# A change to a kernel

A Trainium2 kernel in raw Bass. Each change is traced through the code before it is run; then its result is given, and at the end why.

## The inputs

From the reference program:

~~~python
D_MODEL = 1024
BATCH = 1
SEQ = 128
DEPTH = 1
DEC_BATCH = 1
DEC_SEQ = 512
PAST_LEN = 256
GRID_W = 64
D_MIX = D_MODEL
D_RWKV = D_MIX // 2
D_CONV = D_MIX - D_RWKV
HEAD_DIM = 64
N_RWKV_HEADS = D_RWKV // HEAD_DIM
CONV_WIDTH = 31
LORA_W = 64
LORA_A = 64
LORA_G = 128
N_GROUPS = 4
N_EXP_PER_GROUP = 8
N_EXPERTS = N_GROUPS * N_EXP_PER_GROUP
TOP_K = 2
D_EXPERT = 256
N_MOD = 6
RMS_EPS = 1e-6
LN_EPS = 1e-5
GN_EPS = 64e-5
SHIFT_COLS = 3 * D_RWKV + LORA_W + LORA_A
IN_COLS = SHIFT_COLS + LORA_G + 2 * D_CONV
kernel_name = 'hymba_rwkv7_conformer_hmoe_diffusion_step'
~~~

The reference program's inputs, by name, type and shape:

~~~text
x_prompt: float32 [1, 128, 1024]
x_sample: float32 [1, 512, 1024]
state_rwkv: float32 [1, 1, 2, 8, 64, 64]
c: float32 [1, 1024]
c_ctx: float32 [1024]
ada_w: float32 [1, 1024, 6144]
ada_b: float32 [1, 6144]
norm1_g: float32 [1, 1024]
w_in: float32 [1, 1024, 2816]
tshift_mu: float32 [1, 2, 1664]
decay_w0: float32 [1, 2, 512]
decay_lora_b: float32 [1, 2, 64, 512]
iclr_a0: float32 [1, 2, 512]
iclr_lora_b: float32 [1, 2, 64, 512]
key_k: float32 [1, 2, 512]
key_a: float32 [1, 2, 512]
bonus_r_k: float32 [1, 2, 8, 64]
gate_lora_b: float32 [1, 128, 512]
gn_g: float32 [1, 512]
gn_b: float32 [1, 512]
conv_dw_w: float32 [1, 31, 512]
conv_dw_b: float32 [1, 512]
conv_ln_g: float32 [1, 512]
conv_ln_b: float32 [1, 512]
w_out: float32 [1, 1024, 1024]
norm2_g: float32 [1, 1024]
router_group_w: float32 [1, 1024, 4]
router_group_b: float32 [1, 4]
router_expert_w: float32 [1, 1024, 32]
router_expert_b: float32 [1, 32]
expert_w_gate: float32 [1, 32, 1024, 256]
expert_w_up: float32 [1, 32, 1024, 256]
expert_w_down: float32 [1, 32, 256, 1024]
final_norm_g: float32 [1024]
~~~

## The kernel

This version passes the check below. Parts that the changes do not touch are left out, as marked.

~~~python
from contextlib import ExitStack
import concourse.bass as bass
from concourse import mybir
F32 = mybir.dt.float32
I32 = mybir.dt.int32
U32 = mybir.dt.uint32
ALU = mybir.AluOpType
ACT = mybir.ActivationFunctionType
AX_X = mybir.AxisListType.X
P = 128
D = 1024
KD = D // P
TP, TS = 128, 512
T = TP + TS
TILES = T // P
# ... lines 16 to 57 left out
CONSTS = [("ident", 128), ("headones", 128), ("ones", 128), ("gmask", 128), ("scanmask", 512),
          ("before", 128), ("expiota", 32), ("lanes", 8), ("ovi", 24), ("sel", 2),
          ("lane_row", 128), ("slot_row", NSLOT), ("rank_rows", 96), ("key_row", 32), ("key_col", 1), ("group_of", 32),
          ("lane_at", 128)]
COFF = {}
# ... lines 63 to 66 left out
NLATE = COFF["lane_at"]
# ... lines 68 to 83 left out
class Chain:
    def __init__(self, eng, sem):
        self.eng, self.sem, self.n = eng, sem, 0
    def __call__(self, ins):
        self.n += 1
        ins.then_inc(self.sem, 1)
        self.eng.wait_ge(self.sem, self.n)
    def announce(self, ins, sem, n):
        ins.then_inc(sem, 1)
        self.eng.wait_ge(sem, n)
def build(nc, ins, consts, pos, outs):
    ctx = ExitStack()
    with ctx:
        def sem(name):
            return ctx.enter_context(nc.semaphore(name))
# ... lines 99 to 180 left out
        xt = rege.take(TILES, D)
        regf = Region(unit_at, unit_end)
        adaw = regf.take(NADA, KD * 512)
        adaw3 = view(zbase + 3 * PAIRS * ZT, KD * 512)
        adatmp = regf.take(2, 512)
        post = [rege.take(D // 2) for _ in range(TILES - 1)]
        post_same = rege.take(D // 2)
        gbuf = view(chain_at, T)
        sqr = view(chain_at, D)
        rows = view(chain_at + 2 * D, 4, P)
        parrow, convrow, crow, cgate = (rows[:, n, :] for n in range(4))
        regt = Region(wbase, wbase + 2 * D)
        adab, modblk = regt.take(2, 512), regt.take(2, 512)
        condP = view(set1_end, KD, 32)
        regh = Region(set1_at, set1_end)
        hT = regh.take(KD, T)
        wring = regh.take(NWIN, KD, P)
        modrows = dram("modrows", [2, 6 * D])
        gsigd = dram("gate_sigmoids", [P, T])
        s_const, s_rows, s_lora = sem("constants_landed"), sem("rows_landed"), sem("lora_landed")
        s_adaw = [sem(f"ada_block_landed{b}") for b in range(NADA + 1)]
        s_adab = [sem(f"ada_bias_landed{b}") for b in range(2)]
        s_win = s_egu = [sem(f"w_in_or_gate_up_landed{b}") for b in range(NWIN)]
        EGU_FROM = [16 * len(range(b, 22, NWIN)) for b in range(NWIN)]
        s_xt = s_fin_in = [sem(f"tokens_then_expert_rows_landed{b}") for b in range(TILES)]
# ... lines 206 to 212 stand in the diff
        s_modblk = sem("mod_block_ready")
        s_modT = sem("mod_partials_joined")
        s_adatmp = sem("ada_partials_taken")
        s_modcol = sem("mod_columns_ready")
        s_posadd = sem("position_added")
        s_std, s_xn = sem("row_scale_ready"), sem("tokens_normed")
        s_xT = sem("tokens_transposed")
        s_hTa, s_hTd = sem("hT_low_taken_then_modulated"), sem("hT_high_taken_then_modulated")
        s_zmm = sem("z_tile_summed")
        s_zeva, s_zevd = sem("z_tile_taken_by_scalar"), sem("z_tile_taken_by_vector")
        s_pads = sem("pads_zeroed")
        block = ctx.enter_context(nc.Block())
        def tok_src(i):
            return ins["x_prompt"][0] if i == 0 else ins["x_sample"][0, (i - 1) * P:i * P, :]
        ZTILES = [("cb", 18), ("ca", 14), ("cb", 19), ("ca", 15), ("lora", 12), ("cb", 20), ("ca", 16), ("gate", 13),
                  ("cb", 21), ("ca", 17), ("rkv", 0), ("rkv", 1), ("rkv", 4), ("rkv", 5), ("rkv", 8), ("rkv", 9),
                  ("rkv", 2), ("rkv", 3), ("rkv", 6), ("rkv", 7), ("rkv", 10), ("rkv", 11)]
        NZ = len(ZTILES)
        ZDONE = {tile: n + 1 for n, (_, tile) in enumerate(ZTILES)}
        HALF = T // 2
        FIRST_BLOCKS = (0, 2, 1, 3)
        def ada_buffer(m):
            if m == NADA:
                return NADA, adaw3, 16
            b = m if m < NADA else (m - NADA - 1) % NADA
            return b, adaw[:, b], 16 * (1 + (m - 1) // NADA if m > NADA else 1)
        def ada_load(m):
# ... lines 240 to 243 left out
            sp.dma_start(w, ins["ada_w"][FIRST_BLOCKS[m] if m < 4 else m]).then_inc(s_adaw[b], 16)
            if m >= 4:
# ... lines 246 to 249 left out
                sp.dma_start(adab[0:2, m % 2],
                             ins["ada_b"][0:1, m * 512:(m + 1) * 512].broadcast_to([2, 512])).then_inc(s_adab[m % 2], 16)
        def win_tile(n):
            nc.sync.dma_start(wring[:, n % NWIN].rearrange("p k c -> p (k c)"), ins["w_in"][ZTILES[n][1]]
                              ).then_inc(s_win[n % NWIN], 16)
        def sp_front():
            sp = nc.sync
            sp.dma_start(cst, consts[:, 0:NKEEP]).then_inc(s_const, 16)
            sp.dma_start(crow[0:8, :], ins["c_ctx"].rearrange("(k p) -> k p", p=P)).then_inc(s_xt[0], 16)
            sp.dma_start(crow[8:16, :], ins["c"][0].rearrange("(k p) -> k p", p=P)).then_inc(s_xt[0], 16)
# ... lines 260 to 272 left out
            sp.dma_start(lorab[0:64], ins["decay_lora_b"][0].rearrange("o l c -> l o c")).then_inc(s_lora, 16)
            sp.dma_start(lorab[64:128], ins["iclr_lora_b"][0].rearrange("o l c -> l o c")).then_inc(s_lora, 16)
# ... lines 275 to 308 left out
        def act_front():
            act, chain = nc.scalar, Chain(nc.scalar, a_self)
            at = 0
            for name, src in [("tshift_mu", "o (a b) -> (o a) b"), ("decay_w0", "o (a b) -> (o a) b"),
# ... lines 313 to 315 left out
                a = ins[name][0]
# ... lines 317 to 327 left out
            act.dma_start(convrow[0:CW * 4, :], ins["conv_dw_w"][0].rearrange("t (j p) -> (t j) p", p=P)
                          ).then_inc(s_rows, 16)
            def square_sum(i):
                act.wait_ge(s_xt[i], XT_FRONT[i])
# ... lines 332 to 343 left out
            act.wait_ge(s_xt[0], XT_FRONT[0])
            chain.announce(nc.scalar.activation(cgate[0:16, :], crow[0:16, :], ACT.Exp, scale=-1.0), s_silu, 1)
# ... lines 346 to 397 left out
        def dve_front():
# ... lines 399 to 409 left out
            def position(i):
                dve.wait_ge(s_xt[i], XT_FRONT[i])
# ... lines 412 to 427 left out
            dve.wait_ge(s_silu, 1)
            chain(nc.vector.tensor_scalar(cgate[0:16, :], cgate[0:16, :], 1.0, None, ALU.add))
            chain(nc.vector.reciprocal(cgate[0:16, :], cgate[0:16, :]))
            chain.announce(nc.vector.tensor_tensor(crow[0:16, :], crow[0:16, :], cgate[0:16, :], ALU.mult), s_silu, 2)
# ... lines 432 to 446 left out
            for part in range(2):
# ... lines 448 to 451 left out
                bias = [par[:, PAR["ab"] + 8 * m + 4 * part:PAR["ab"] + 8 * m + 4 * part + 4].unsqueeze(2).broadcast_to([P, 4, 2])
# ... lines 453 to 455 left out
                chain.announce(nc.vector.scalar_tensor_tensor(into[1], into[1], 1.0,
                                                              n1g[:, ks].unsqueeze(2).broadcast_to([P, 4, 2]),
# ... lines 458 to 471 left out
        def pool_front():
            nc.gpsimd.wait_ge(s_adamm, 4)
            for a in range(8):
                nc.gpsimd.dma_start(SL[0:64, a].rearrange("v (h k) -> v h k", h=2),
                                    ins["state_rwkv"][0, 0, a // 4, 2 * (a % 4):2 * (a % 4) + 2].rearrange("h v k -> v h k")
                                    ).then_inc(s_sl, 16)
            for i in range(8):
                nc.gpsimd.wait_ge(s_modblk, i + 1)
                nc.gpsimd.dma_start(modrows[:, (4 + i) * 512:(5 + i) * 512], modblk[0:2, i % 2]
# ... lines 481 to 524 left out
        def pe_front():
            pe = nc.tensor
            pe.wait_ge(s_const, 16)
            at = NPAR + CW * 4
            pe.wait_ge(s_silu, 2)
# ... lines 530 to 694 left out
        def sp_mix():
            sp = nc.sync
            for ev, u, i in order("sp") + [("final", NU - 1, 0)]:
# ... lines 698 to 703 left out
                elif ev == "zst":
                    sp.wait_ge(s_zeva, u + 1)
                    sp.wait_ge(s_zevd, u + 1)
                    sp.dma_start(gsigd, gbuf).then_inc(s_gst, 16)
# ... lines 708 to 739 left out
                elif ev == "final":
                    for use in ("la0", "la1"):
                        wait_read(sp, u, use)
                    sp.wait_ge(s_gst, 16)
                    sp.dma_start(gateb, ins["gate_lora_b"][0]).then_inc(s_gateb, 16)
                    sp.dma_start(gsig, gsigd).then_inc(s_gateb, 16)
                    for c in range(2):
                        sp.dma_start(mrow[16 * c:16 * c + 16], modrows[c, 3 * D:5 * D].rearrange("(a p) -> a p", p=P)
                                     ).then_inc(s_rw, 16)
                    sp.dma_start(mrow[32:40], ins["norm2_g"][0].rearrange("(a p) -> a p", p=P)).then_inc(s_rw, 16)
                    sp.dma_start(rw_[:, :, 0:4], ins["router_group_w"][0].rearrange("(k p) n -> p k n", p=P)
                                 ).then_inc(s_rw, 16)
                    sp.dma_start(rw_[:, :, 4:36], ins["router_expert_w"][0].rearrange("(k p) n -> p k n", p=P)
                                 ).then_inc(s_rw, 16)
                    sp.dma_start(rb[:, 0:4], ins["router_group_b"].broadcast_to([P, 4])).then_inc(s_rw, 16)
                    sp.dma_start(rb[:, 4:36], ins["router_expert_b"].broadcast_to([P, 32])).then_inc(s_rw, 16)
# ... lines 756 to 758 left out
                    sp.dma_start(wout, ins["w_out"][0].rearrange("(k p) n -> p k n", p=P)).then_inc(s_wout, 16)
# ... lines 760 to 912 left out
        def dve_mix(chain, events):
# ... lines 914 to 916 left out
            for ev, u, i in events:
# ... lines 918 to 1032 left out
                elif ev.startswith("gram"):
                    for q in (2 * int(ev[4:]), 2 * int(ev[4:]) + 1):
                        wait_filled(dve, u, f"g{q}")
                        chain.announce(nc.vector.tensor_tensor(
                            GM[b][:, GC * (q % 2) + 4 * (q // 2):GC * (q % 2) + 4 * (q // 2) + 4, :], psum[BANK[f"g{q}"]][:, :].rearrange("p (n c) -> p n c", c=P),
                            const("gmask").unsqueeze(1).broadcast_to([P, 4, P]), ALU.mult),
# ... lines 1039 to 1072 left out
                elif ev.startswith("inv") and ev[3:].isdigit():
# ... lines 1074 to 1081 left out
                    for t in range(cuts[part], cuts[part + 1], -1):
                        w = [P, t, 16 - t]
                        tmp = WTMP[:, 0:t, t:16]
                        chain(nc.vector.tensor_tensor(tmp, UL[:, 0:t, t:t + 1].broadcast_to(w),
                                                      WI[:, t:t + 1, t:16].broadcast_to(w), ALU.mult))
# ... lines 1087 to 1089 left out
                elif ev == "st":
                    g, n = step_at(u, 0), len(chunks(u, 0))
                    if u == 0:
                        dve.wait_ge(s_gst, 16)
# ... lines 1094 to 1111 left out
                elif ev == "S":
# ... lines 1113 to 1116 left out
                    new, pc = ST[:, (i + 1) % 2, 0:n], PC[b][:, i::steps(u)].unsqueeze(2).broadcast_to([P, n, C])
# ... lines 1118 to 1314 left out
        NB = 6
# ... lines 1316 to 1328 left out
        late = regp.take(NLATE - NKEEP)
        after_late = regp.at
        x2_all, sh2b = regp.take(TILES, D), regp.take(2, D)
        x2 = [x2_all[:, (i - 1) % TILES] for i in range(TILES)]
# ... lines 1333 to 1343 left out
        h2 = regs.take(D)
# ... lines 1345 to 1355 left out
        h2d, x2d = dram("tokens_for_experts", [T, D]), dram("residual_rows", [T, D])
# ... lines 1357 to 1365 left out
        s_wo, s_x2, s_h2, s_h2st = (sem(n) for n in (
# ... lines 1367 to 1377 left out
        def sp_out():
            sp = nc.sync
            sp.wait_ge(s_placest, 16 * (TILES - 1))
            sp.wait_ge(s_Y, step_at(NU - 2, steps(NU - 2) - 1) + 1)
            experts_load(range(len(FIXED_EXPERTS) - 1))
            sp.wait_ge(s_gvar, 5)
            for i in range(1, TILES):
                sp.dma_start(x2[i], placed[(i - 1) * P:i * P, :]).then_inc(s_x2in, 16)
            sp.wait_ge(s_Y, step_at(NU - 1, 2))
            for c in (1, 0):
                sp.dma_start(g1b[:, c], modrows[c:c + 1, 2 * D:3 * D].broadcast_to([P, D])).then_inc(s_x2in, 16)
            sp.wait_ge(s_cn, 4)
            for c in (1, 0):
                sp.dma_start(gain2[:, c], modrows[c:c + 1, 4 * D:5 * D].broadcast_to([P, D])).then_inc(s_modb, 16)
            sp.wait_ge(s_mixa, 1)
            sp.dma_start(x2[0], tok_src(0)).then_inc(s_modb, 16)
            sp.dma_start(h2, ins["norm2_g"].broadcast_to([P, D])).then_inc(s_modb, 16)
            sp.wait_ge(s_mixa, PAIRS)
            for c in (1, 0):
                sp.dma_start(sh2b[:, c], modrows[c:c + 1, 3 * D:4 * D].broadcast_to([P, D])).then_inc(s_modb, 16)
            sp.dma_start(late, consts[:, NKEEP:NLATE]).then_inc(s_modb, 16)
            sp.wait_ge(s_s0, 2)
            for a in range(8):
                sp.dma_start(outs["new_state"][0, 0, a // 4, 2 * (a % 4):2 * (a % 4) + 2].rearrange("h v k -> v h k"),
                             SL[0:64, a].rearrange("v (h k) -> v h k", h=2)).then_inc(s_outst, 16)
# ... lines 1403 to 1413 stand in the diff
            sp = nc.sync
            if t < NB:
                return
            if LOADS[t - NB] == "overflow":
                sp.wait_ge(s_gu, OVAT + 1)
            elif part < 2:
                sp.wait_ge(s_gu, LAST_USE[LOADS[t - NB]] + 1)
            else:
                sp.wait_ge(s_edown, LAST_USE[LOADS[t - NB]] + 1)
        def experts_load(turns):
            sp = nc.sync
            number = {}
            for parts in ((0, 1), (2,)):
                for t in turns:
                    k, b = LOADS[t], ebuf[t % NB]
                    buffer_free(t, parts[0])
                    if t < len(FIXED_EXPERTS):
                        number[t] = FIXED_EXPERTS[k - FIXED]
                    elif t not in number:
                        number[t] = sp.value_load(eid[0:1, k:k + 1].bitcast(I32), min_val=0, max_val=NEXP - 1)
                    for m in parts:
                        name = ("expert_w_gate", "expert_w_up", "expert_w_down")[m]
                        sp.dma_start(view(b + 2048 * m, 2048), ins[name][0, bass.ds(number[t], 1)].rearrange(
                            "o (p c) f -> p (o c f)", p=P)).then_inc((s_egu, s_edw)[m == 2][t % NB], 16)
        def load_groups():
# ... lines 1439 to 1451 left out
        def pe_out():
# ... lines 1453 to 1530 left out
            def turn(q):
                i = WTILES[q]
                for h, taken in ((0, s_xTa), (1, s_xTd)):
# ... lines 1534 to 1538 left out
                    for k in range(4):
                        mm = nc.tensor.transpose(psum[4 + h][:, k * P:(k + 1) * P],
                                                 x2[i][:, (4 * h + k) * P:(4 * h + k + 1) * P], ident)
# ... lines 1542 to 1555 left out
            for q, i in enumerate(WTILES):
                if i == 0:
                    pe.wait_ge(s_mixa, 5)
                for n in range(2):
# ... lines 1560 to 1571 left out
                    mm.then_inc(s_wo, 1)
# ... lines 1573 to 1586 left out
        def dve_out(chain):
# ... lines 1588 to 1643 left out
            chain.announce(nc.vector.scalar_tensor_tensor(
                gcol, mcol[:, 0:32].rearrange("p (c m k) -> p c m k", m=2, k=KD)[:, :, 1], 1.0,
                mcol[:, 32:40].unsqueeze(1).broadcast_to([P, 2, KD]), ALU.add, ALU.mult), s_rwtaken, 1)
# ... lines 1647 to 1661 left out
                    if j < PAIRS - 1:
                        chain(ins_)
                chain.announce(ins_, s_mixa, 5)
            yp = ysum[:, :, 0:TP]
            dve.wait_ge(s_gmean, 6)
            chain.announce(nc.vector.scalar_tensor_tensor(yp, psum[4][:, :].rearrange("p (j t) -> p j t", t=TP),
                                                          -1.0 / 64, yp, ALU.mult, ALU.add), s_gd, 9)
            dve.wait_ge(s_x2in, 16 * (TILES + 1))
            def taken(q):
                dve.wait_ge(s_xt2, 2 * q + 2)
                if q:
                    dve.wait_ge(s_lg, q)
                chain.announce(nc.vector.tensor_copy(xT[:, 4:8], psum[5][:, :].rearrange("p (k t) -> p k t", t=P)),
                             s_xTd, q + 1)
            def residual(q, n):
                i = WTILES[q]
                if q == 0 and n == 0:
                    prompt_scaled()
                o = slice(n * 512, n * 512 + 512)
                dve.wait_ge(s_wo, 2 * q + n + 1)
                chain(nc.vector.tensor_tensor(xtmp[:, o], psum[2 * ((q + 1) % 2) + n][:, :], g1b[:, int(i > 0), o], ALU.mult))
                chain.announce(nc.vector.tensor_tensor(x2[i][:, o], x2[i][:, o], xtmp[:, o], ALU.add), s_x2, 2 * q + n + 1)
            def row_scale(q):
                i = WTILES[q]
                dve.wait_ge(s_std, TILES + q + 1)
# ... lines 1687 to 1693 stand in the diff
                                                            ALU.mult, ALU.add), s_h2, q + 1)
            def top_two(q):
                i = WTILES[q]
                im, im4 = const("expiota"), const("expiota")[:, 0:4]
                gate, group, first, second = (low4[:, n:n + 1] for n in range(4))
                dve.wait_ge(s_lg, q + 1)
                chain(nc.vector.scalar_tensor_tensor(lg, psum[6 + q % 2][:, 36 * i:36 * i + 36], small[:, 16 + i:17 + i],
                                                     lgc[:, int(i > 0)], ALU.mult, ALU.add))
                chain(nc.vector.tensor_reduce(gate, lg[:, 0:4], AX_X, ALU.max))
                chain(nc.vector.scalar_tensor_tensor(cand[:, 0:4], lg[:, 0:4], gate, im4, ALU.is_ge, ALU.mult))
                chain(nc.vector.tensor_reduce(group, cand[:, 0:4], AX_X, ALU.min))
                chain(nc.vector.tensor_scalar(gexp[:, i], lg[:, 0:4], gate, None, ALU.subtract))
                chain(nc.vector.tensor_scalar(sel, const("group_of"), group, -1e30, ALU.not_equal, ALU.mult))
                chain(nc.vector.tensor_tensor(sel, sel, lg[:, 4:36], ALU.add))
                chain(nc.vector.max(top8, sel))
                for k, low_ in ((0, first), (1, second)):
                    if k:
                        chain(nc.vector.scalar_tensor_tensor(sel, oh[:, 0, i], -1e30, sel, ALU.mult, ALU.add))
                    chain(nc.vector.scalar_tensor_tensor(cand, sel, top8[:, k:k + 1], im, ALU.is_ge, ALU.mult))
                    chain(nc.vector.tensor_reduce(low_, cand, AX_X, ALU.min))
                    chain(nc.vector.tensor_scalar(oh[:, k, i], im, low_, None, ALU.is_equal))
                chain(nc.vector.tensor_tensor(both[:, i], oh[:, 0, i], oh[:, 1, i], ALU.add))
                after = total if q == TILES - 1 else before_[:, WTILES[q + 1]]
                chain.announce(nc.vector.tensor_tensor(after, before_[:, i], both[:, i], ALU.add), s_oh, q + 1)
                chain.announce(nc.vector.tensor_tensor(t3[:, i:i + 1], top8[:, 1:2], top8[:, 0:1], ALU.subtract), s_mx, q + 1)
# ... lines 1719 to 1727 left out
            for c in range(2):
                chain(nc.vector.tensor_tensor(rwg[:, c].rearrange("p (k e) -> p k e", e=36), rw_,
                                              gcol[:, c].unsqueeze(2).broadcast_to([P, KD, 36]), ALU.mult))
# ... lines 1731 to 1734 left out
            for c in range(2):
                chain(nc.vector.scalar_tensor_tensor(gain2[:, c], gain2[:, c], 1.0, h2, ALU.add, ALU.mult))
            expert_input(0)
            for q in range(TILES - 2):
# ... lines 1739 to 1741 left out
                if q == 0:
                    dve.wait_ge(s_rwsum, 3)
                    chain.announce(nc.vector.tensor_tensor(
                        lgc, psum[6][:, LBC:LBC + 72].rearrange("p (c e) -> p c e", e=36),
                        rb.unsqueeze(1).broadcast_to([P, 2, 36]), ALU.add), s_rwtaken, 3)
# ... lines 1747 to 1759 left out
        def act_out(chain):
# ... lines 1761 to 1782 left out
            act_mix(chain, [("final", LAST, 0)])
            for j in range(4):
                act.wait_ge(s_cn, j + 1)
                g, b_ = PAR["clg"] + j, PAR["clb"] + j
                chain.announce(nc.scalar.activation(conv[:, j], conv[:, j], ACT.Silu, bias=par[:, b_:b_ + 1],
                                                  scale=par[:, g:g + 1]), s_mixc, j + 1)
            act.wait_ge(s_gd, 9)
            chain.announce(nc.scalar.activation(sq_p, ysum[:, :, 0:TP], ACT.Square), s_gsq, 9)
            def taken(q):
                act.wait_ge(s_xt2, 2 * q + 1)
                if q:
                    act.wait_ge(s_lg, q)
                chain.announce(nc.scalar.activation(xT[:, 0:4], psum[4][:, :].rearrange("p (k t) -> p k t", t=P),
                                                  ACT.Copy), s_xTa, q + 1)
            for q, i in enumerate(WTILES):
                if q == 0:
                    nc.scalar.preload_act_table_set("natural_log_exp_and_others")
                    act.wait_ge(s_gv, 6)
                    chain(nc.scalar.activation(rstd_p, rstd_p, ACT.Ln))
                    chain.announce(nc.scalar.activation(rstd_p, rstd_p, ACT.Exp, scale=-0.5), s_gstd, 6)
                if q:
                    taken(q - 1)
                if q == TILES - 1:
                    taken(q)
                act.wait_ge(s_x2, 2 * q + 2)
                chain(nc.scalar.activation(xsq, x2[i], ACT.Square, scale=D ** -0.5, accum_out=small[:, i:i + 1]))
# ... lines 1809 to 1819 stand in the diff
                                       routing.take(3, 32))
        kc, rank, vec = routing.take(1), routing.take(1), routing.take(3)
        vrow = routing.take(3, 32)
        nti, ntf, ob, back = routing.take(32), routing.take(33), routing.take(32), routing.take(32)
        isov, slot = routing.take(TILES, 32), routing.take(TILES, 32)
        pick = routing.take(2, TILES, 32)
        where, lane_tile = routing.take(2, 2 * TILES), routing.take(2, 2 * TILES)
        t1, t2 = routing.take(TILES), routing.take(TILES)
        vals = routing.take(NLANE, 3)
        lane_hot = routing.take(NLANE, P)
        tile_hot = routing.take(NLANE, NSLOT)
        tile_val = routing.take(NLANE, 3, NSLOT)
        inc, ova, ovc, oint = routing.take(32), routing.take(32), routing.take(32), routing.take(2)
        rows0 = routing.take(1)
        lane_at = routing.take(P)
        past, less, stride_less = pick[:, 0], pick[:, 1], ova
        PAIR0 = slice(FIXED_EXPERTS[1], FIXED_EXPERTS[2] + 1, FIXED_EXPERTS[2] - FIXED_EXPERTS[1])
        NG = 4
        regm = Region(zbase, wbase)
        xe, xeT = regm.take(NG, D), regm.take(2, KD, P)
        hid, hidT = regm.take(2, 256), regm.take(2, 2, P)
        eo = regm.take(3, D)
        rtab = regm.take(5)
        last_at, last_hot = regm.take(1), regm.take(TILES, P)
        gain_step, gain_first = regm.take(D), view(ebuf[NB - 1] - D, D)
        assert after_late <= ebuf[NB - 1] - D
# ... lines 1846 to 1853 left out
        x2e, fgain = rege.take(TILES, D), rege.take(D)
# ... lines 1855 to 1879 left out
        s_fg, s_xf, s_fout = sem("final_gains_landed"), sem("final_sum_ready"), sem("final_ready")
        from concourse.bass import IndirectOffsetOnAxis as At
        def dve_route(chain):
# ... lines 1883 to 1893 left out
            chain(nc.vector.tensor_tensor(prod[e_], onehot[e_].unsqueeze(1).broadcast_to(v3),
                                          const("rank_rows")[e_].rearrange("p (v e) -> p v e", e=32), ALU.mult))
            chain(nc.vector.tensor_reduce(vec[e_], prod[e_], AX_X, ALU.add))
            chain.announce(nc.vector.tensor_tensor(diag[e_], ident[e_, e_].unsqueeze(1).broadcast_to(v3),
                                                   vec[e_].unsqueeze(2).broadcast_to(v3), ALU.mult), s_pos, 2)
# ... lines 1899 to 1906 left out
            chain(nc.vector.tensor_tensor(pick0, oh[:, :, :, PAIR0],
                                          lane0.unsqueeze(1).broadcast_to([P, 2, TILES, 2]), ALU.mult))
            chain(nc.vector.tensor_reduce(mark0.rearrange("p (k i) -> p k i", i=TILES), pick0, AX_X, ALU.add))
            chain(nc.vector.tensor_scalar(mark0, mark0, -1.0, None, ALU.add))
            dve.wait_ge(s_const, 32)
            for k in range(2):
                at, sl = slice(k * TILES, (k + 1) * TILES), [P, TILES, P]
                chain.announce(nc.vector.tensor_tensor(lane_hot[:, at], lane_at.unsqueeze(1).broadcast_to(sl),
                                                       mark0[:, at].unsqueeze(2).broadcast_to(sl), ALU.is_equal),
# ... lines 1916 to 1931 left out
            chain(nc.vector.tensor_tensor(past, in_expert, room.unsqueeze(1).broadcast_to(B5), ALU.subtract))
            chain(nc.vector.scalar_tensor_tensor(tail, past, float(-TAIL), is_hot.unsqueeze(1).broadcast_to(B5),
                                                 ALU.is_ge, ALU.mult))
            chain(nc.vector.scalar_tensor_tensor(less, tail, float(more), stride_less.unsqueeze(1).broadcast_to(B5),
# ... lines 1936 to 1939 left out
            chain(nc.vector.tensor_tensor(slot, past, base.unsqueeze(1).broadcast_to(B5), ALU.add))
            chain(nc.vector.scalar_tensor_tensor(isov, past, 0.0, back.unsqueeze(1).broadcast_to(B5), ALU.is_ge, ALU.mult))
# ... lines 1942 to 1945 left out
            chain(nc.vector.tensor_tensor(pick, oh, slot.unsqueeze(1).broadcast_to(four), ALU.mult))
# ... lines 1947 to 1957 left out
            for k in range(2):
                at = slice(k * TILES, (k + 1) * TILES)
                sl, st, sv = [P, TILES, P], [P, TILES, NSLOT], [P, TILES, 3, NSLOT]
                chain(nc.vector.tensor_tensor(lane_hot[:, at], lane_at.unsqueeze(1).broadcast_to(sl),
                                              lane_tile[:, 0, at].unsqueeze(2).broadcast_to(sl), ALU.is_equal))
                chain(nc.vector.tensor_tensor(tile_hot[:, at], const("slot_row").unsqueeze(1).broadcast_to(st),
                                              lane_tile[:, 1, at].unsqueeze(2).broadcast_to(st), ALU.is_equal))
                chain.announce(nc.vector.tensor_tensor(tile_val[:, at], tile_hot[:, at].unsqueeze(2).broadcast_to(sv),
                                                       vals[:, at].unsqueeze(3).broadcast_to(sv), ALU.mult), s_pos, 2 + k + 1)
# ... lines 1967 to 1982 left out
            chain.announce(nc.vector.scalar_tensor_tensor(ovid[:, 0:NOV].bitcast(I32), psum[7][:, 0:NOV], float(P),
                                                          const("lanes")[:, 0:1].broadcast_to([P, NOV]), ALU.mult, ALU.add),
                           s_ids, 2)
        def act_route(chain):
            act = nc.scalar
            act.wait_ge(s_wo, 2 * TILES)
            for n in range(NG):
                ins_ = nc.scalar.activation(xe[:, n], ones[:, 0:1].broadcast_to([P, D]), ACT.Copy, scale=0.0)
# ... lines 1991 to 2002 left out
            nc.tensor.matmul(in_expert, const("before"), both.rearrange("p i e -> p (i e)"), start=True, stop=False)
# ... lines 2004 to 2013 left out
                    pe.wait_ge(s_first, n // TILES + 1)
                mm = nc.tensor.matmul(psum[1][:, 0:2], lane_hot[:, n], vals[:, n, 0:2],
                                      start=(n == 0), stop=(n == NLANE - 1))
            mm.then_inc(s_rows0, 1)
            for n in range(NLANE):
                if n % TILES == 0:
                    pe.wait_ge(s_pos, 2 + n // TILES + 1)
                mm = nc.tensor.matmul(psum[3][:, 0:3 * NSLOT], lane_hot[:, n], tile_val[:, n].rearrange("p v s -> p (v s)"),
                                      start=(n == 0), stop=(n == NLANE - 1))
            mm.then_inc(s_tabsum, 1)
            pe.wait_ge(s_pos, 5)
            nc.tensor.matmul(psum[7][:, 0:NOV], ones[0:32, :], ovc[0:32, 0:NOV],
                             start=True, stop=True).then_inc(s_tabsum, 1)
        def gather(pool, n):
            if n >= NG:
                pool.wait_ge(s_et, n - NG + 1)
            pool.indirect_dma_start(out=xe[:, n % NG], out_offset=None, in_=h2d,
                                    in_offset=At(ap=(tab[:, ROWS[n][0], 0:1] if n else rows0).bitcast(U32), axis=0),
                                    bounds_check=T - 1, oob_is_err=False).then_inc(s_gat[n % NG], 16)
        def scatter(pool, n):
            pool.wait_ge(s_eod, n + 1)
            pool.indirect_dma_start(out=yexp, out_offset=At(ap=tab[:, ROWS[n][0], 1:2].bitcast(U32), axis=0),
                                    in_=eo[:, n % 2], in_offset=None,
                                    bounds_check=2 * T - 1, oob_is_err=False).then_inc(s_escat[n % 2], 16)
        def pool_experts(chain):
# ... lines 2039 to 2045 stand in the diff
                gather(pool, n)
            pool.indirect_dma_start(out=yexp, out_offset=At(ap=tab[:, ROWS[NSTAT][0], 1:2].bitcast(U32), axis=0),
                                    in_=xe[:, NG - 1], in_offset=None,
                                    bounds_check=2 * T - 1, oob_is_err=False).then_inc(s_clear, 16)
            pool.wait_ge(s_clear, 16)
            for n in range(NSTAT):
                if n + NG - 1 < NTILE:
                    gather(pool, n + NG - 1)
                if n == OVAT - 2:
                    pool_overflow()
                scatter(pool, n)
        def overflow_rounds(engine):
            engine.wait_ge(s_ids, 2)
            return engine.value_load(ovid[0:1, 23:24].bitcast(I32), min_val=1, max_val=NOV)
        def slot_column(n):
            return slots.rearrange("(p a) b -> p a b", p=P)[:, bass.ds(n, 1), :]
        def weight_row(n):
            return ovrows.rearrange("(p a) b -> p a b", p=P)[:, bass.ds(n, 1), :]
        def pool_overflow():
            pool = nc.gpsimd
            rounds = overflow_rounds(pool)
            last_token, last_row, last_weight = pool.to_reg(T - 1), pool.to_reg(2 * T - 1), pool.to_reg(NEXP * P - 1)
            buffer = ebuf[OVTURN % NB]
            pool.wait_ge(s_slotst, 32)
            with pool.Fori(0, rounds) as i:
                pool.wait_ge(s_clear, i * 16 + 16)
                pool.dma_start(rtab[:, 0:4].unsqueeze(1).bitcast(I32), slot_column(i + NTILE)).then_inc(s_rtab, 16)
                pool.dma_start(rtab[:, 4:5].unsqueeze(1).bitcast(I32), weight_row(i), allow_slow_non_contiguous=True).then_inc(s_rtab, 16)
                pool.wait_ge(s_rtab, i * 32 + 32)
                pool.sem_inc(s_ovgo, 1)
                pool.indirect_dma_start(out=eo[:, 2], out_offset=None, in_=h2d,
                                        in_offset=At(ap=rtab[:, 0:1].bitcast(U32), axis=0),
                                        bounds_check=last_token, oob_is_err=False).then_inc(s_ovin, 16)
                pool.wait_ge(s_edown, LAST_USE[LOADS[OVTURN - NB]] + 1)
                for m, name in enumerate(("expert_w_gate", "expert_w_up", "expert_w_down")):
                    pool.indirect_dma_start(out=view(buffer + 2048 * m, 2048), out_offset=None,
                                            in_=ins[name][0].rearrange("e (p c) f -> (e p) (c f)", p=P),
                                            in_offset=At(ap=rtab[:, 4:5].bitcast(U32), axis=0),
                                            bounds_check=last_weight, oob_is_err=False).then_inc(s_ovin, 16)
                pool.wait_ge(s_ovdve, i * 4 + 4)
                pool.sem_inc(s_ovgo, 1)
                pool.indirect_dma_start(out=yexp, out_offset=At(ap=rtab[:, 1:2].bitcast(U32), axis=0),
                                        in_=eo[:, 2], in_offset=None,
# ... lines 2089 to 2097 stand in the diff
            rounds = overflow_rounds(pe)
            gu, wd = wview(ebuf[OVTURN % NB])
            pe.wait_ge(s_eTa, OVAT + 1)
            pe.wait_ge(s_eTd, OVAT + 1)
            pe.wait_ge(s_eod, OVAT)
            with pe.Fori(0, rounds) as i:
                pe.wait_ge(s_ovin, i * 64 + 64)
                for c in range(KD):
                    mm = nc.tensor.transpose(psum[c // 4][:, (c % 4) * P:(c % 4 + 1) * P], eo[:, 2, c::KD], ident)
                mm.then_inc(s_ovpe, 1)
                pe.wait_ge(s_ovact, i * 2 + 1)
                pe.wait_ge(s_ovdve, i * 4 + 1)
                for c in range(KD):
                    mm = nc.tensor.matmul(psum[2 + OVP][:, :], xeT[:, OVP, c], gu[:, :, c, :], start=(c == 0), stop=(c == KD - 1))
                mm.then_inc(s_ovpe, 1)
                pe.wait_ge(s_ovdve, i * 4 + 2)
                for c in range(2):
                    mm = nc.tensor.transpose(psum[4][:, c * P:(c + 1) * P], hid[:, OVP, c::2], ident)
                mm.then_inc(s_ovpe, 1)
                pe.wait_ge(s_ovdve, i * 4 + 3)
                for h in range(2):
                    for c in range(2):
                        mm = nc.tensor.matmul(psum[5 + h][:, :], hidT[:, OVP, c], wd[:, c, h * 512:(h + 1) * 512],
                                              start=(c == 0), stop=(c == 1))
                mm.then_inc(s_ovpe, 1)
        def act_overflow():
# ... lines 2124 to 2132 left out
        def dve_overflow():
# ... lines 2134 to 2136 left out
            with dve.Fori(0, rounds) as i:
# ... lines 2138 to 2140 left out
                nc.vector.scalar_tensor_tensor(eo[:, 2], gain_step, rtab[:, 3:4], gain_first, ALU.mult, ALU.add
# ... lines 2142 to 2231 left out
        def dve_experts(chain):
# ... lines 2233 to 2239 left out
            def gains(n):
                if n >= 2:
                    dve.wait_ge(s_escat[n % 2], 16 * (n // 2))
                if n == 0:
                    dve.wait_ge(s_fg, 32)
                    chain(nc.vector.tensor_tensor(gain_step, gain_step, gain_first, ALU.subtract))
                chain(nc.vector.scalar_tensor_tensor(eo[:, n % 2], gain_step, tab[:, ROWS[n][0], 3:4], gain_first,
# ... lines 2247 to 2254 left out
            def last_marks():
                chain(nc.vector.tensor_copy(last_at, tab[:, ROWS[NSTAT][0], 0:1].bitcast(I32)))
                for i in range(TILES):
                    chain(nc.vector.tensor_scalar(last_hot[:, i], const("lane_row"), float(P * i), last_at,
                                                  ALU.add, ALU.is_equal))
            dve.wait_ge(s_tab, 1)
            turned(0)
            for n in range(NTILE):
                if n == OVAT:
                    dve_overflow()
                dve.wait_ge(s_silu2, n + 1)
                chain.announce(nc.vector.tensor_tensor(hid[:, n % 2], hid[:, n % 2], psum[2 + n % 2][:, 256:512],
                                                     ALU.mult), s_hid, n + 1)
                dve.wait_ge(s_ht, n + 1)
                chain.announce(nc.vector.tensor_copy(hidT[:, n % 2], psum[4][:, 0:256].rearrange("p (k t) -> p k t", t=P)),
                             s_hT, n + 1)
                if n + 1 < NTILE:
                    turned(n + 1)
                gains(n)
                out(n)
                if n == 2:
                    last_marks()
        def tok_dst(i):
            return outs["y_prompt"][0] if i == 0 else outs["y_sample"][0, (i - 1) * P:i * P, :]
        def sp_end():
# ... lines 2280 to 2288 stand in the diff
            sp.wait_ge(s_clear, rounds * 16 + 16)
# ... lines 2290 to 2295 stand in the diff
            sp.wait_ge(s_outst, 128 + 16 * TILES)
        BY_TENSOR = 4
        def sum_bank(i, h):
            return psum[((0, 1), (2, 3), (4, 7))[i % 3][h]]
        def pe_end():
            pe = nc.tensor
# ... lines 2302 to 2308 stand in the diff
                if i >= 3:
                    pe.wait_ge(s_xf, i - 2)
                for h in range(2):
                    mm = nc.tensor.matmul(sum_bank(i, h)[:, :], last_hot[:, i], eo[:, EOL, 512 * h:512 * h + 512],
                                          start=(i >= BY_TENSOR), stop=True)
                mm.then_inc(s_ysum, 1)
            pe.wait_ge(s_hT, NTILE)
            pe.wait_ge(s_hid, NTILE)
            second(0)
            pe.wait_ge(s_eod, NTILE)
            last(0)
            for i in range(1, BY_TENSOR):
                second(i)
                last(i)
            for i in range(BY_TENSOR, TILES):
# ... lines 2324 to 2334 stand in the diff
                chain.announce(nc.vector.tensor_tensor(x2e[:, i, 512:D], x2e[:, i, 512:D], sum_bank(i, 1)[:, :],
                                                       ALU.add), s_xf, i + 1)
            residual(0)
            for i in range(TILES):
                if i + 1 < TILES:
                    residual(i + 1)
                y = ya[:, i]
                dve.wait_ge(s_std, 2 * TILES + i + 1)
                chain.announce(nc.vector.scalar_tensor_tensor(y, x2e[:, i], small[:, 16 + i:17 + i], fgain,
                                                            ALU.mult, ALU.mult), s_fout, i + 1)
        def act_end(chain):
            act = nc.scalar
            nc.scalar.preload_act_table_set("natural_log_exp_and_others")
            for i in range(TILES):
                act.wait_ge(s_xf, i + 1)
                chain(nc.scalar.activation(fsq, x2e[:, i], ACT.Square, scale=D ** -0.5, accum_out=small[:, i:i + 1]))
                chain(nc.scalar.activation(small[:, 8 + i:9 + i], small[:, i:i + 1], ACT.Ln, bias=rms_eps))
                chain.announce(nc.scalar.activation(small[:, 16 + i:17 + i], small[:, 8 + i:9 + i], ACT.Exp, scale=-0.5),
                               s_std, 2 * TILES + i + 1)
        @block.sync
        def _(sp):
            sp_front()
            sp_mix()
# ... lines 2358 to 2366 stand in the diff
            experts_load([NB - 1])
            for turns in load_groups():
                experts_load(turns)
            sp_end()
        @block.scalar
        def _(act):
            chain = act_front()
            act_mix(chain, order("act"))
            act_out(chain)
            act_experts(chain)
            act_end(chain)
        @block.vector
        def _(dve):
            chain = dve_front()
            dve_pads(chain)
            dve_mix(chain, order("dve"))
            dve_out(chain)
            dve_route(chain)
            dve_experts(chain)
            dve_end(chain)
        @block.gpsimd
        def _(pool):
            chain = Chain(nc.gpsimd, g_self)
            pool_front()
            pool_mix()
            pool_experts(chain)
# ... lines 2393 to 2401 left out
def _constants():
# ... lines 2403 to 2416 left out
    c["lane_at"] = np.tile([reversed_bits(n, 7) for n in range(P)], (P, 1))
# ... lines 2418 to 2448 left out
_INS = ("x_prompt", "x_sample", "state_rwkv", "c", "c_ctx", "ada_w", "ada_b", "norm1_g", "w_in", "tshift_mu",
# ... lines 2450 to 2452 left out
        "expert_w_gate", "expert_w_up", "expert_w_down", "final_norm_g")
# ... lines 2454 to 2470 left out
~~~

## The check

Each version is built for the chip and then run in the instruction-level simulator with its race detector on. The run must end, and the outputs must be finite and agree with the reference within bounds. A version can fail by a data race, a semaphore race, a deadlock, NaN or inf, wrong values, a read of memory that it has not written, or a refusal by the build. The simulator fills memory that was never written with NaN and refuses most reads of bytes that still belong to an earlier tile.

## Change 1, to the kernel above

~~~diff
--- before.py
+++ after.py
@@ -206,7 +206,7 @@
         XT_FRONT = [48, 48] + [32] * (TILES - 2)
         s_modst = [sem(f"mod_block_stored{b}") for b in range(2)]
         d_self, a_self, g_self = sem("vector_step"), sem("scalar_step"), sem("pool_step")
-        s_silu, s_gst = sem("cond_silu_done"), sem("gate_sigmoids_stored")
+        s_silu, s_gst = sem("cond_silu_done"), sem("gate_sigmoids_then_residual_stored")
         s_rowsT = sem("rows_transposed")
         s_condT = sem("cond_columns_ready")
         s_adamm = sem("ada_block_summed")
@@ -1403,11 +1403,12 @@
             sp.wait_ge(s_outst, 128)
         def gain_rows_load():
             sp = nc.sync
-            sp.wait_ge(s_h2st, 32 * 2)
+            sp.wait_ge(s_wo, 2 * TILES)
+            sp.dma_start(gain_step, modrows[1:2, 5 * D:6 * D].broadcast_to([P, D])).then_inc(s_fg, 16)
+            sp.dma_start(lane_at, consts[:, NLATE:NLATE + P]).then_inc(s_const, 16)
+            sp.wait_ge(s_gst, 16 * (1 + TILES))
             sp.wait_ge(s_lg, 2)
             sp.dma_start(gain_first, modrows[0:1, 5 * D:6 * D].broadcast_to([P, D])).then_inc(s_fg, 16)
-            sp.wait_ge(s_wo, 2 * TILES)
-            sp.dma_start(gain_step, modrows[1:2, 5 * D:6 * D].broadcast_to([P, D])).then_inc(s_fg, 16)
         def landings(t):
             return sum(LOADS[n] != "overflow" for n in range(t % NB, t + 1, NB))
         def buffer_free(t, part):
@@ -1687,7 +1688,7 @@
             def expert_input(q):
                 i = WTILES[q]
                 if q:
-                    dve.wait_ge(s_h2st, 32 * q)
+                    dve.wait_ge(s_h2st, 16 * q)
                 chain(nc.vector.tensor_tensor(h2, x2[i], gain2[:, int(i > 0)], ALU.mult))
                 row_scale(q)
                 chain.announce(nc.vector.scalar_tensor_tensor(h2, h2, small[:, 16 + i:17 + i], sh2b[:, int(i > 0)],
@@ -1809,11 +1810,11 @@
                 chain(nc.scalar.activation(small[:, 8 + i:9 + i], small[:, i:i + 1], ACT.Ln, bias=rms_eps))
                 chain.announce(nc.scalar.activation(small[:, 16 + i:17 + i], small[:, 8 + i:9 + i], ACT.Exp, scale=-0.5),
                                s_std, TILES + q + 1)
+                act.dma_start(x2d[i * P:(i + 1) * P, :], x2[i]).then_inc(s_gst, 16)
+                act.wait_ge(s_h2, q + 1)
+                act.dma_start(h2d[i * P:(i + 1) * P, :], h2).then_inc(s_h2st, 16)
                 if q == TILES - 1:
                     act_route(chain)
-                act.wait_ge(s_h2, q + 1)
-                act.dma_start(h2d[i * P:(i + 1) * P, :], h2).then_inc(s_h2st, 16)
-                act.dma_start(x2d[i * P:(i + 1) * P, :], x2[i]).then_inc(s_h2st, 16)
         NLANE = 2 * TILES
         routing = Region(zbase + 6 * D + 512, wbase)
         key, gt, onehot, prod, diag = (routing.take(32), routing.take(32), routing.take(32), routing.take(3, 32),
@@ -2039,7 +2040,7 @@
             pool = nc.gpsimd
             pool.wait_ge(s_ge, 1)
             pool.wait_ge(s_rows0, 2)
-            pool.wait_ge(s_h2st, 32 * TILES)
+            pool.wait_ge(s_h2st, 16 * TILES)
             gather(pool, 0)
             pool.wait_ge(s_tab, 1)
             for n in range(1, NG - 1):
@@ -2089,9 +2090,8 @@
                                         bounds_check=last_row, oob_is_err=False).then_inc(s_clear, 16)
         def pool_end(chain):
             pool = nc.gpsimd
-            pool.wait_ge(s_fg, 64)
             for i in range(TILES):
-                pool.wait_ge(s_fin_in[i], XT_FRONT[i] + 32)
+                pool.wait_ge(s_fin_in[i], XT_FRONT[i] + 48)
                 chain.announce(nc.gpsimd.tensor_tensor(x2e[:, i], x2e[:, i], ya[:, i], ALU.add), s_acc, i + 1)
         def pe_overflow():
             pe = nc.tensor
@@ -2280,9 +2280,6 @@
             sp = nc.sync
             rounds = overflow_rounds(sp)
             sp.wait_ge(s_edown, NSTAT)
-            sp.dma_start(x2e, x2d.rearrange("(i p) d -> p i d", p=P)).then_inc(s_fg, 16)
-            sp.dma_start(fgain, ins["final_norm_g"].rearrange("(o n) -> o n", o=1).broadcast_to([P, D])
-                         ).then_inc(s_fg, 16)
             sp.wait_ge(s_et, NTILE)
             for b in range(2):
                 sp.wait_ge(s_escat[b], 16 * len(range(b, NSTAT, 2)))
@@ -2290,6 +2287,9 @@
             for i in range(TILES):
                 for k, dst in enumerate((ya[:, i], yb[i])):
                     sp.dma_start(dst, yexp[k * T + i * P:k * T + (i + 1) * P, :]).then_inc(s_fin_in[i], 16)
+                sp.dma_start(x2e[:, i], x2d[i * P:(i + 1) * P, :]).then_inc(s_fin_in[i], 16)
+            sp.dma_start(fgain, ins["final_norm_g"].rearrange("(o n) -> o n", o=1).broadcast_to([P, D])
+                         ).then_inc(s_fg, 16)
             for i in range(TILES):
                 sp.wait_ge(s_fout, i + 1)
                 sp.dma_start(tok_dst(i), ya[:, i]).then_inc(s_outst, 16)
@@ -2302,7 +2302,7 @@
             def second(i):
                 if i >= 3:
                     pe.wait_ge(s_xf, i - 2)
-                pe.wait_ge(s_fin_in[i], XT_FRONT[i] + 32)
+                pe.wait_ge(s_fin_in[i], XT_FRONT[i] + 48)
                 for h in range(2):
                     nc.tensor.matmul(sum_bank(i, h)[:, :], ident, yb[i][:, 512 * h:512 * h + 512], start=True, stop=False)
             def last(i):
@@ -2324,11 +2324,11 @@
                 last(i)
         def dve_end(chain):
             dve = nc.vector
-            dve.wait_ge(s_fg, 64)
+            dve.wait_ge(s_fg, 48)
             def residual(i):
                 dve.wait_ge(s_acc, i + 1)
                 if i >= BY_TENSOR:
-                    dve.wait_ge(s_fin_in[i], XT_FRONT[i] + 32)
+                    dve.wait_ge(s_fin_in[i], XT_FRONT[i] + 48)
                     chain(nc.vector.tensor_tensor(x2e[:, i], x2e[:, i], yb[i], ALU.add))
                 dve.wait_ge(s_ysum, i + 1)
                 chain(nc.vector.tensor_tensor(x2e[:, i, 0:512], x2e[:, i, 0:512], sum_bank(i, 0)[:, :], ALU.add))
@@ -2358,9 +2358,8 @@
             sp_out()
             experts_load([len(FIXED_EXPERTS) - 1])
             gain_rows_load()
-            sp.dma_start(lane_at, consts[:, NLATE:NLATE + P]).then_inc(s_const, 16)
             sp.wait_ge(s_ids, 1)
-            sp.wait_ge(s_h2st, 32 * TILES)
+            sp.wait_ge(s_h2st, 16 * TILES)
             for t in range(len(FIXED_EXPERTS), NB - 1):
                 experts_load([t])
             sp.wait_ge(s_gat[0], 16)
~~~

### Trace

1. Hunks in order.
   - `s_gst` gets a new label.
   - `gain_rows_load`: `gain_step` and `lane_at` are loaded after `s_wo` alone. `gain_first` then waits for `s_gst` 16*(1+TILES) and `s_lg` 2.
   - `expert_input`: `s_h2st` 32*q becomes 16*q.
   - `act_out`: the `x2d` store moves ahead of the `s_h2` wait and counts on `s_gst`; the `h2d` store follows; `act_route` moves last.
   - `pool_experts`: threshold 16*TILES.
   - `pool_end`: the `s_fg` wait goes, and `s_fin_in` rises to +48.
   - `sp_end`: the single `x2e` load becomes one per tile on `s_fin_in[i]`; `fgain` comes later.
   - `second`, `dve_end`: +48, and `s_fg` 48.
   - Sync block: the old `lane_at` load goes, and `s_h2st` is 16*TILES.

2. Constants: T = 640, so TILES = 5. The new `s_gst` total is 16 + 5*16 = 96, which equals `16 * (1 + TILES)`. `s_h2st` ends at 5*16 = 80, and both late waits ask for 80.

3. Can the old `s_gst >= 16` waits be met by a residual store instead of the sigmoid store? They stand in `sp_mix` "final" and in `dve_mix` "st" at u = 0. The first residual store follows `act.wait_ge(s_x2, 2 * q + 2)`, which the vector engine announces in `dve_out`, after its "st" wait. The sync wait precedes the `wout` load in the same branch, and the residual rests on `s_wo` from the product of that weight. Both waits have passed before the count can move beyond 16. The value 96 needs every increment, so no partial landing can stand in for another.

4. The single `h2` buffer. At q = 0 there is no wait; the scalar engine waits for `s_h2` 1 and stores, giving 16. At q = 1 the vector engine waits for 16, at q = 2 for 32, at q = 4 for 64. Store q is issued only after `s_h2` q+1, so at the wait for 16*q exactly q stores have been issued, and the count means all of them landed. The Trainium skill warns that two DMAs in flight on one semaphore can fill each other's counts; here full totals are demanded.

5. Is `x2[i]` final when its store is issued earlier? The announcements at `s_x2` 2q+1 and 2q+2 cover its two halves, and the scalar engine waits for the second before the square. `expert_input` only reads `x2[i]`. Nothing printed writes the row between the two old positions, so the move is between readers.

6. Does `gain_first` still wait for the readers of what it covers? Its view ends at `ebuf[NB - 1]`, above `after_late`, which can put it over residual rows. The old wait for 64 ensured that stores q = 0 and 1 had landed. Now 96 ensures all five residual stores. Store q = 4 is issued after the scalar engine passed `s_h2` 4, so the vector reads of q = 0 to 3 are done as well. `s_lg` 2 remains, and `s_wo` 10 is waited for first. The new condition is at least as strong for the first two tiles.

7. `gain_step` and `lane_at` lose `s_h2st` 64 and `s_lg` 2. Both lie between `zbase` and `wbase`: `gain_step` begins at zbase + 4096 + 2048 + 512 + 512 + 3072 + 5 + 1 + 640 = zbase + 10886, if `take` adds no padding. What would the lost waits have guarded? Only a buffer last used in tiles 0 or 1; buffers shared by all tiles were never guarded by them. Residual rows have that shape, but they come from `regp`. The scalar engine already fills `xe` from `zbase` after `s_wo` 2*TILES, which is consistent with the area being released by the last output product. The earlier owners' exact addresses are in left-out lines; no printed reader contradicts the move.

8. Constant semaphore: `lane_at` still raises `s_const` from 16 to 32 once, and `dve_route` waits for 32. The printed 16-wait in `pe_front` is far ahead of `s_wo` 10. This closes.

9. Could the moved `act_route` deadlock? The scalar engine now needs `s_h2` 5 before it. That value comes from `expert_input(4)`, local to `dve_out`, which needs `s_h2st` 64 (tiles 0 to 3, already issued), `s_std` TILES+5 (announced just before) and `s_x2`. None comes from `act_route`. `dve_route` begins after `dve_out`. The tail of `dve_out` is partly left out; the printed lines show no cycle.

10. Sync engine: it waits for `s_gst` 96, which needs scalar stores up to q = 4, hence `s_h2` 4. Loads these need (`g1b`, `gain2`, `sh2b`, `h2`, the `x2` rows and `late`) are issued in `sp_out`, earlier. `lane_at` is also issued before the block. No loop.

11. Lost orderings on `x2d` and on expert buffers. The wait for 80 no longer covers residual stores, while `experts_load` may overwrite those rows. The same sync queue passed 96 in `gain_rows_load` before reaching it, so the stores had landed. The same wait orders `x2d` writes before the reads in `sp_end`. The Pool engine needs only `h2d`, which 80 covers.

12. The end. Per tile three loads raise `s_fin_in[i]`: tile 0 from 48 to 96, tile 2 from 32 to 80, tile 4 likewise. Pool, tensor and vector waits all use +48, so `ya`, `yb` and `x2e` are in. Pool's add drops `s_fg`, but `x2e` now rides on the tile's own count. The vector engine waits for `s_acc` before touching `x2e`. `s_fg` sums 16 + 16 + 16 = 48, and the last is `fgain`, awaited in `dve_end`. `gains(0)` asks for 32; `fgain` is issued only after `s_et` NTILE and all scatters, so it cannot meet that wait early.

13. Loading `x2e` and `fgain` later than before only adds waits in front of their writes. Operand shapes match: a [128, 1024] slice each side.

14. Weighing: no printed line yields a fault. The riskiest new access is the early `gain_step`/`lane_at` write, closed by `sp.wait_ge(s_wo, 2 * TILES)` as far as the printed layout shows; next is the reuse of `s_gst`, closed by the chain through `s_x2`. A pass is forecast, with the left-out layout and routing lines as the remaining doubt.

Verdict before the run: it passes the check (chance of passing: 77 in 100).

### Result

The version passed the check.

## Why change 1 passed

A near version failed with a semaphore race:

~~~text
SemaphoreRace: DVE (I-4456) waits for semaphore $201 expert_input_stored >= 32, which can be met by Activation (I-2027) (incremented it to 16), Activation (I-2029) (incremented it to 32) and also by Activation (I-2029) (incremented it to 32), Activation (I-2040) (incremented it to 48): on hardware the wait may pass after either.
~~~

From that version to this one (the hunks that bear on the fault; 3 others are left out):

~~~diff
--- before.py
+++ after.py
@@ -1404,9 +1404,10 @@
         def gain_rows_load():
             sp = nc.sync
-            sp.wait_ge(s_h2st, 32 * 2)
+            sp.wait_ge(s_wo, 2 * TILES)
+            sp.dma_start(gain_step, modrows[1:2, 5 * D:6 * D].broadcast_to([P, D])).then_inc(s_fg, 16)
+            sp.dma_start(lane_at, consts[:, NLATE:NLATE + P]).then_inc(s_const, 16)
+            sp.wait_ge(s_gst, 16 * (1 + TILES))
             sp.wait_ge(s_lg, 2)
             sp.dma_start(gain_first, modrows[0:1, 5 * D:6 * D].broadcast_to([P, D])).then_inc(s_fg, 16)
-            sp.wait_ge(s_wo, 2 * TILES)
-            sp.dma_start(gain_step, modrows[1:2, 5 * D:6 * D].broadcast_to([P, D])).then_inc(s_fg, 16)
         def landings(t):
             return sum(LOADS[n] != "overflow" for n in range(t % NB, t + 1, NB))
@@ -1688,5 +1689,5 @@
                 i = WTILES[q]
                 if q:
-                    dve.wait_ge(s_h2st, 32 * q)
+                    dve.wait_ge(s_h2st, 16 * q)
                 chain(nc.vector.tensor_tensor(h2, x2[i], gain2[:, int(i > 0)], ALU.mult))
                 row_scale(q)
@@ -1810,5 +1811,5 @@
                 chain.announce(nc.scalar.activation(small[:, 16 + i:17 + i], small[:, 8 + i:9 + i], ACT.Exp, scale=-0.5),
                                s_std, TILES + q + 1)
-                act.dma_start(x2d[i * P:(i + 1) * P, :], x2[i]).then_inc(s_h2st, 16)
+                act.dma_start(x2d[i * P:(i + 1) * P, :], x2[i]).then_inc(s_gst, 16)
                 act.wait_ge(s_h2, q + 1)
                 act.dma_start(h2d[i * P:(i + 1) * P, :], h2).then_inc(s_h2st, 16)
~~~

The easiest place to break was `dve.wait_ge(s_h2st, 16 * q)`, which lets the vector engine overwrite the single `h2` buffer.

In the near version the store of `x2[i]` counted on `s_h2st` and stood before `act.wait_ge(s_h2, q + 1)`. The residual store of q = 1, likely I-2040, then waited for `s_x2` 4 and not for the vector engine's passage of `s_h2st >= 32`. I-2027 and I-2029 are likely the residual and `h2` stores of q = 0. The message says I-2029 and I-2040 can meet the wait as well as I-2027 and I-2029, so 32 does not name the stores that landed.

Now the residual store ends in `.then_inc(s_gst, 16)`, and `s_h2st` counts `h2d` stores alone. Store q follows `s_h2` q+1, which the vector engine announces only after its wait for 16*q. So at most q stores can be counted there, and the value needs them all.

The stores moved to `s_gst` are awaited later only by `sp.wait_ge(s_gst, 16 * (1 + TILES))`, 96, the full total of one sigmoid store and five residual stores.

The rule comes from the message; the Trainium skill's DMA page supports it, advising one semaphore per in-flight slot.

On a chip. No chip run of this version is shown, and a pass in the simulator leaves that open.

The trace in hindsight. The forecast was right. Step 4 decided it: the `h2d` stores are alone on `s_h2st`, each gated by `s_h2`, so 16*q is always a full count. Steps 2 and 3 did the same for `s_gst` at 96.

Step 3 leaned on an unprinted tensor-engine wait for `wout`. A printed line closes it too: `dve.wait_ge(s_x2in, 16 * (TILES + 1))` precedes every residual, and its last loads are issued in `sp_out`, after `sp_mix`.

Step 7 rested on left-out addresses, and step 9 on left-out tail lines of `dve_out`; the pass settles both for the simulator only. Step 14 ranked the early `gain_step` write as riskiest, while the near run points to the `s_h2st` count.

To carry over. When a DMA store is moved ahead of the wait that gated it, check every intermediate threshold on its completion semaphore: if the store is one that a waiter's wait does not count, and is ordered neither after that wait nor after the increments that it counts, its increment can stand in for another's, unless it counts on a semaphore that, once the store can be issued, is awaited only at its full total.
